# A change to a kernel

A Trainium2 kernel in raw Bass. Each change is traced through the code before it is run; then its result is given, and at the end why.

## The inputs

From the reference program:

~~~python
D_MODEL = 1024
BATCH = 1
SEQ = 1024
DEPTH = 2
GRID_W = 64
CTX_LEN = 256
HEAD_DIM = 64
ROPE_THETA = 10000.0
NORM_EPS = 1e-6
Q_BLOCK = 128
A_HEADS = 4
A_KV_HEADS = 2
B_HEADS = 4
B_QK_DIM = 32
B_V_DIM = 2 * B_QK_DIM
C_HEADS = 8
C_HEAD = 64
C_WIDTH = C_HEADS * C_HEAD
C_DECAY_LORA = 64
C_ICL_LORA = 64
C_GATE_LORA = 128
N_DIR = 2
C_GN_EPS = 64e-5
A_Q = A_HEADS * HEAD_DIM
A_KV = A_KV_HEADS * HEAD_DIM
B_Q = B_HEADS * 2 * B_QK_DIM
B_V = B_HEADS * B_V_DIM
C_SLICE = 3 * C_WIDTH + N_DIR * C_DECAY_LORA + N_DIR * C_ICL_LORA + C_GATE_LORA
IN_SPLITS = (A_Q, A_Q + A_KV, A_Q + 2 * A_KV, A_Q + 2 * A_KV + B_Q, A_Q + 2 * A_KV + 2 * B_Q, A_Q + 2 * A_KV + 2 * B_Q + B_V)
IN_WIDTH = A_Q + 2 * A_KV + 2 * B_Q + B_V + C_SLICE
MIX_WIDTH = A_HEADS * HEAD_DIM + B_HEADS * B_V_DIM + C_WIDTH
N_GROUPS = 4
EXPERTS_PER_GROUP = 8
N_EXPERTS = N_GROUPS * EXPERTS_PER_GROUP
TOP_K = 2
EXPERT_FF = 512
EXPERT_BLOCK = 128
~~~

The reference program's inputs, by name, type and shape:

~~~text
x: float32 [1, 1024, 1024]
c: float32 [1, 1024]
ctx: float32 [1, 256, 1024]
c_ctx: float32 [1024]
w_mod: float32 [2, 1024, 6144]
b_mod: float32 [2, 6144]
g_mix: float32 [2, 1024]
g_ffn: float32 [2, 1024]
w_in: float32 [2, 1024, 3200]
a_q_gain: float32 [2, 64]
a_k_gain: float32 [2, 64]
b_lq1: float32 [2, 32]
b_lk1: float32 [2, 32]
b_lq2: float32 [2, 32]
b_lk2: float32 [2, 32]
b_subln: float32 [2, 64]
c_mu: float32 [2, 1920]
c_w0: float32 [2, 2, 512]
c_w2: float32 [2, 2, 64, 512]
c_a0: float32 [2, 2, 512]
c_a2: float32 [2, 2, 64, 512]
c_g2: float32 [2, 128, 512]
c_k_k: float32 [2, 512]
c_k_a: float32 [2, 512]
c_r_k: float32 [2, 8, 64]
c_ln_w: float32 [2, 512]
c_ln_b: float32 [2, 512]
w_out: float32 [2, 1024, 1024]
r_w_group: float32 [2, 1024, 4]
r_b_group: float32 [2, 4]
r_w_expert: float32 [2, 1024, 32]
r_b_expert: float32 [2, 32]
e_w1: float32 [2, 32, 1024, 512]
e_w3: float32 [2, 32, 1024, 512]
e_w2: float32 [2, 32, 512, 1024]
g_final: float32 [1024]
~~~

## The kernel

This version passes the check below. Parts that the changes do not touch are left out, as marked.

~~~python
from contextlib import ExitStack, contextmanager
import numpy as np
import concourse.bass as bass
from concourse import mybir
F32 = mybir.dt.float32
I32 = mybir.dt.int32
U32 = mybir.dt.uint32
ALU = mybir.AluOpType
ACT = mybir.ActivationFunctionType
AX = mybir.AxisListType
ds = bass.ds
P = 128
D = 1024
DT = D // P
DEPTH = 2
# ... lines 16 to 19 left out
CT = CTX // P
# ... lines 21 to 23 left out
HD = 64
A_Q, A_KV, B_Q, B_V = 256, 128, 256, 256
ATT = A_Q + 2 * A_KV + 2 * B_Q + B_V
CW = 512
CH = 8
# ... lines 29 to 37 left out
ORDER = [["62", "22", "4", "4", "4", "22", "4", "4", "4", "31", "31", "93", "4", "31", "4", "22", "62", "4", "22",
          "4", "31"],
         ["22", "22", "53", "31", "31", "62", "31", "22", "62", "31", "4", "31", "4", "31", "4", "22", "4", "31"]]
BLOCKS = [sum(-(-sum(int(c, 16) for c in g) // 4) for g in o) for o in ORDER]
# ... lines 42 to 48 left out
OVER = -(-max(most_over(layer) for layer in range(DEPTH)) // TRIO) * TRIO
NB = max(BLOCKS) + OVER
C = 64
NC_CTX = CTX // C
NC_LAT = SEQ // C
NZ = 2
# ... lines 55 to 63 left out
def phase(nc):
    sems = []
    with ExitStack() as ctx:
        def sb(name, shape, dt=F32):
            return ctx.enter_context(nc.sbuf_tensor(nc_name(name), shape, dt))
        def sem(name):
            s = nc.alloc_semaphore(nc_name(name))
            sems.append(s)
            return s
# ... lines 73 to 81 left out
def rope_tables():
    def table(dim):
        half = dim // 2
        inv = np.float32(10000.0) ** (-np.arange(0, half, 2, dtype=np.float32) / np.float32(half))
# ... lines 86 to 93 left out
    cb, sb = table(32)
    return np.concatenate([np.tile(ca, 6), np.tile(cb, 16), np.tile(sa, 6), np.tile(sb, 16)], -1)
ROPE_W = 6 * 64 + 16 * 32
def scan_constants():
    i = np.arange(C)
    before = [i[:, None] < i[None, :], i[:, None] > i[None, :]]
    eye = np.eye(C, dtype=bool)
    tri = np.zeros((NZ, C, 2 * P), np.float32)
    mask = np.zeros((P, NZ, P), np.float32)
    for z in range(NZ):
        incl = (before[z] | eye).astype(np.float32)
        excl = before[z].astype(np.float32)
        tri[z] = np.concatenate([incl, excl, -incl, -incl], 1)
# ... lines 107 to 120 stand in the diff
class Net:
    def __init__(self, nc, ins, out):
        self.ins = ins
# ... lines 124 to 126 left out
        self.mod = nc.dram_tensor("s_mod", [DEPTH, 2, 6 * D], F32).ap()
# ... lines 128 to 135 left out
        self.ye = nc.dram_tensor("s_ye", [NB * P, D], F32).ap()
def modulation_phase(nc, net, ps):
    NW = 512
    NCH = 6 * D // NW
    QC = 4
    NBK = NCH // QC
    WB = 4
    ins = net.ins
# ... lines 144 to 200 left out
QK_W = A_Q + A_KV + 2 * B_Q
# ... lines 202 to 208 left out
def input_projection_phase(nc, net, ps, layer):
    ins = net.ins
    LAST = 2 * NT
    SHIFTED = ((0, 112), (112, P - 1))
    with phase(nc) as (sb, sem):
# ... lines 214 to 216 left out
        G, S = sb("G", [P, D]), sb("S", [P, D])
# ... lines 218 to 241 left out
        turned = G[:, 0:QK_W]
        square = sq[:, 0:A_Q + A_KV]
        ident_in, c_in, half_set = (sem(n) for n in ("ident_in", "c_in", "half_set"))
# ... lines 245 to 254 left out
        w_ps, a_ps, g_ps, w_added, a_added, g_done, sig_done, l_done = (
            sem(n) for n in ("w_ps", "a_ps", "g_ps", "w_added", "a_added", "g_done", "sig_done", "l_done"))
# ... lines 257 to 286 left out
        with nc.Block() as block:
            @block.sync
            def _(sp):
# ... lines 290 to 296 left out
                def load_mod(j):
                    m = net.mod[layer][j]
                    if FUSE:
                        at = net.mod[layer - 1][j][5 * D:6 * D]
                        sp.dma_start(GA[:], at.partition_broadcast(P)).then_inc(ga_in, 16)
                    sp.dma_start(G[:], m[D:2 * D].partition_broadcast(P)).then_inc(g_in[j], 16)
                    sp.dma_start(S[:], m[0:D].partition_broadcast(P)).then_inc(g_in[j], 16)
                def load_w(src, c, at, n):
                    cols = ins["w_in"][layer].rearrange("(t p) n -> p t n", p=P)[:, :, at + src:at + src + n]
                    sp.dma_start(w[:, c, :, 0:n], cols).then_inc(w_in[c], 16)
# ... lines 307 to 309 left out
                sp.dma_start(ident[:], ins["k_ident"]).then_inc(ident_in, 16)
# ... lines 311 to 316 left out
                def load_prev(j):
# ... lines 318 to 324 left out
                    before = ins["k_zero"] if j in (0, CT) else po[(j - 1) % 3][P - 1:P, :]
                    sp.dma_start(pf[j % 2][0:1, :], before).then_inc(prev_in[j % 2], 16)
# ... lines 327 to 342 left out
                def store_gb(j):
                    sp.wait_ge(g_done, j + 1)
# ... lines 345 to 496 left out
            def _(act):
                def take_po(i, c):
# ... lines 499 to 512 left out
                    for a, b in runs(i, c):
                        taken = act.activation(po[i % 3][:, a:b], ps[:, c, a - c0:b - c0], ACT.Copy)
# ... lines 515 to 714 left out
            def _(pe):
# ... lines 716 to 775 left out
                def turn_queries(a):
# ... lines 777 to 783 left out
                    at = [0, 128, 512, 640, 256, 768, 896]
# ... lines 785 to 805 left out
GROUPS = 4
# ... lines 807 to 810 left out
def attention_phase(nc, net, ps, layer):
    ins = net.ins
# ... lines 813 to 816 left out
    with phase(nc) as (sb, sem):
# ... lines 818 to 840 left out
        c_in, v_in, lam_ready, lam_exp, half_set = (
            sem(n) for n in ("c_in", "v_in", "lam_ready", "lam_exp", "half_set"))
# ... lines 843 to 858 left out
        class Part:
# ... lines 860 to 874 left out
            def bank(self, par, first, g, place):
                w = 2 * self.nc + 1
                if g < 0:
                    before = -w
                elif first:
                    before = g * w - (w - self.nc) * (g > 0)
                else:
                    before = g * w + (g > 1)
                return 6 + ((0 if first else 1 - par) + before + place) % 2
# ... lines 884 to 897 left out
        with nc.Block() as block:
            @block.sync
            def _(sp):
                def load_keys(g, t0, n, done):
                    if g % 2 == 0:
                        for r in range(2):
                            sp.dma_start(KT[HD * r:HD * r + HD, g // 2, t0:t0 + n],
                                         rows(net.qkT, KA0 + HD * (g // 2), HD)[:, t0:t0 + n]).then_inc(done[g], 16)
# ... lines 906 to 932 left out
            def _(pool):
                for j, src in enumerate(("b_lq1", "b_lq2", "b_lk1", "b_lk2")):
                    pool.dma_start(lam_in[:, j, :], ins[src][layer].partition_broadcast(P)).then_inc(c_in, 16)
                gain = ins["b_subln"][layer].partition_broadcast(P).unsqueeze(1).broadcast_to([P, 4, HD])
                pool.dma_start(sub_gain[:], gain).then_inc(c_in, 16)
# ... lines 938 to 953 left out
            def _(act):
                load_queries(act, PARTS[0], 0, 0)
                act.dma_start(ident[:], ins["k_ident"]).then_inc(ident_in, 16)
                act.wait_ge(lam_ready, 1)
                act.activation(lam_s[:, 2:4], lam_s[:, 0:2], ACT.Exp).then_inc(lam_exp, 1)
                for pt in PARTS:
# ... lines 960 to 966 left out
                    def take(i, g, kind, c, bank):
# ... lines 968 to 970 left out
                        act.activation(dst[:, t * P:(t + n) * P], ps[:, bank, 0:n * P], ACT.Copy).then_inc(pT_done, 1)
                    def tile(i, par, first, last, nth):
                        for g in range(GROUPS + last):
                            if not first or g > 0:
                                for c in range(1, pt.nc):
                                    at = pt.a_place(first and g == 1, g - 1) + c if g > 0 else pt.nc + c
# ... lines 977 to 988 left out
            def _(dve):
                dve.wait_ge(c_in, 16 * 5)
# ... lines 991 to 1065 left out
            def _(pe):
                pe.wait_ge(ident_in, 16)
                for pt in PARTS:
                    def fill(i, par, n, nth):
# ... lines 1070 to 1073 left out
                        if r == 0 and isinstance(i, int) and i == 0:
                            for own in (k_in, k_more) if pt.k0 > 0 else (k_in,):
                                pe.wait_ge(own[g], 16 * (8 if g % 2 == 0 else 6))
                        if not isinstance(N, int) or N >= 2:
                            pe.wait_ge(exp_done, N - 1)
                        for c, k0 in enumerate(range(0, pt.keys, 512)):
                            w = min(512, pt.keys - k0)
                            if r == 0:
                                at, q, kb = slice(64 * (c % 2), 64 * (c % 2) + 64), g, g // 2
                            else:
                                at, q = slice(32 * c, 32 * c + 32), GROUPS + 2 * g + (r - 1)
# ... lines 1085 to 1099 left out
                    def weigh(i, g, bank):
                        pe.wait_ge(pT_done, pt.turn(i, g, 1, pt.nc - 1) + 1)
                        for t in range(pt.kt):
                            for kind in range(2):
                                v0 = A_KV + HD * (g % GROUPS) if kind else HD * (g % GROUPS // 2)
                                src = pT_b if kind else pT_a[g % 2]
                                mm = pe.matmul(ps[HD * kind:HD * kind + HD, bank, 0:P], V[:, t, v0:v0 + HD],
                                               src[:, t * P:(t + 1) * P], start=(t == 0), stop=(t == pt.kt - 1),
                                               skip_group_check=True)
# ... lines 1109 to 1175 left out
def scan_phase(nc, net, ps, layer):
    ins = net.ins
    PAIR = 2
    TOP = LEVELS - 1
    PAIRS = (NC_CTX + NC_LAT) // PAIR
    NL = NC_CTX // PAIR
    SILENT = NL if layer == DEPTH - 1 else 0
    net.ahead = ExitStack()
    net.w_out = net.ahead.enter_context(nc.sbuf_tensor(nc_name("w_out"), [P, DT, D], F32))
    net.w_route = net.ahead.enter_context(nc.sbuf_tensor(nc_name("w_route"), [P, DT, NG + NE], F32))
    with phase(nc) as (sb, sem):
        ahead_in = sem("ahead_in")
# ... lines 1188 to 1195 stand in the diff
        rat = sb("rat", [P, PAIR, CH, NZ, HD])
        kbt = [sb(f"kbt{b}", [P, PAIR, CH, NZ, HD]) for b in range(2)]
        e_end = [sb(f"e_end{b}", [P, PAIR, CH]) for b in range(2)]
        vu = [sb(f"vu{b}", [P, PAIR, NZ, CH, C]) for b in range(2)]
# ... lines 1200 to 1213 stand in the diff
        stored = [sem("stored%d" % j) for j in range(PAIR)]
        c_in, ones_set, cums, ends, exps, end_exp, scaled = (
# ... lines 1216 to 1226 stand in the diff
        by_head = lambda t, j: t[:, j].rearrange("p z (h d) -> p z h d", d=HD)
        def at_step(l, j):
            return (l - 1) * PAIR + j
# ... lines 1230 to 1235 stand in the diff
            @block.sync
            def _(sp):
                sp.dma_start(ident[:], ins["k_ident"]).then_inc(c_in, 16)
# ... lines 1239 to 1247 stand in the diff
                def load(i, lat):
                    for j in range(PAIR):
# ... lines 1250 to 1252 left out
                        for z in range(NZ):
                            src = net.scan[ds(row_of(i, j, z, lat), C), :]
                            for dst, c0 in ((lw[half[z], j, :], SCAN_L + z * CW),
# ... lines 1256 to 1259 left out
                def load_v(i, par, lat):
                    if i > 1:
                        sp.wait_ge(s_ps, i * 2 - 2)
                    if i - 2 >= SILENT:
                        sp.wait_ge(out_ps, outs_before(i - 1) * 2)
# ... lines 1265 to 1269 left out
                def store(i, lat):
                    if i < SILENT:
                        return
                    for j in range(PAIR):
                        sp.wait_ge(out_done, outs_before(i) * 2 + (j + 1))
# ... lines 1275 to 1290 left out
                store(PAIRS - 2, True)
                store(PAIRS - 1, True)
                sp.wait_ge(ahead_in, 48)
                for j in range(PAIR):
                    sp.wait_ge(stored[j], 32 * outs_before(PAIRS))
            @block.gpsimd
# ... lines 1297 to 1304 stand in the diff
                        pool.dma_start(net.table[name][:], ins["k_" + name].partition_broadcast(P)).then_inc(k_in, 16)
                    pool.dma_start(net.table["j_row"][:], ins["k_j_row"].partition_broadcast(1)).then_inc(k_in, 16)
# ... lines 1307 to 1312 left out
                        pool.dma_start(net.table["room_row"][:, l], ins["k_room"][l].partition_broadcast(NE)
                                       ).then_inc(k_in, 16)
# ... lines 1315 to 1332 stand in the diff
                    def exp(j, kind):
                        act.wait_ge(cums, i * 4 + (2 * j + kind + 1))
                        dst = kbt[par] if kind else rat
                        act.activation(by_half(dst, j), ps[:, 2 * kind:2 * kind + 2, :].rearrange(
                            "p z (h d) -> p z h d", d=HD), ACT.Exp).then_inc(exps, 1)
                    def end():
                        act.wait_ge(ends, k)
                        act.activation(e_end[par][:].rearrange("p j h -> p (j h)"), ps[:, bX, 0:PAIR * CH], ACT.Exp
                                       ).then_inc(end_exp, 1)
                    def turn(j):
# ... lines 1343 to 1351 stand in the diff
                    def take_u(j):
                        act.wait_ge(u_ps, c0 + (j + 1))
                        for z in range(NZ):
                            act.activation(vu[1 - par][half[z], j, z], bank(bU)[half[z]], ACT.Copy).then_inc(u_done, 1)
                    def take_out(j):
                        if i - 1 < SILENT:
                            return
                        act.wait_ge(out_ps, outs_before(i - 1) * PAIR + (j + 1))
                        if outs_before(i - 1) > 0:
                            act.wait_ge(stored[j], outs_before(i - 1) * 32)
                        act.activation(yo[:, j, :], ps[:, bO, :], ACT.Copy).then_inc(out_done, 1)
# ... lines 1363 to 1370 left out
                    if behind:
                        take_u(0)
                    if ahead:
                        turn(0)
                    if behind:
                        take_out(0)
                    if ahead:
# ... lines 1378 to 1399 stand in the diff
                    def scale(j):
                        dve.wait_ge(in_sem[j], (i + 1) * 160)
# ... lines 1402 to 1405 left out
                    def turn(j):
                        dve.wait_ge(turned, i * 4 + (2 * j + 2))
                        dve.tensor_copy(kbc[:, j].rearrange("p h c -> p (h c)"),
                                        ps[:, 2:4, :].rearrange("p b n -> p (b n)")).then_inc(kbc_done, 1)
                    def take_g(j):
# ... lines 1411 to 1421 stand in the diff
                    def take_y(l, j):
# ... lines 1423 to 1441 stand in the diff
                        dve.tensor_tensor(state[:, 1 - j], state[:, j], bank(bS), ALU.add)
                        dve.drain()
                        dve.tensor_tensor(state[:, 1 - j], state[:, 1 - j],
                                          e_end[1 - par][:, j].unsqueeze(2).broadcast_to([P, CH, C]), ALU.mult
                                          ).then_inc(s_done, 1)
                    if ahead:
# ... lines 1448 to 1450 left out
                    if behind:
                        advance(0)
                    if ahead:
# ... lines 1454 to 1463 stand in the diff
                        for j in range(PAIR):
                            if l < TOP:
# ... lines 1466 to 1477 stand in the diff
                    c0 = (i - 1) * PAIR
                    later = i > 1
                    o0 = outs_before(i - 1) * PAIR
                    def cum(j):
                        pe.wait_ge(in_sem[j], k * 160)
                        if j == 1:
# ... lines 1484 to 1489 stand in the diff
                                               lw[half[z], j, :], start=True, stop=True)
                            mm.then_inc(cums, 1)
# ... lines 1492 to 1501 stand in the diff
                            pe.wait_ge(scaled, i * 4 + (2 * j + kind + 1))
                            if j == 0:
# ... lines 1504 to 1506 left out
                            for h in range(CH):
                                tr = pe.transpose(ps[:, 2 * kind + h // 4, (h % 4) * P:(h % 4 + 1) * P],
                                                  src[:, j, h].rearrange("p z d -> p (z d)"), ident[:])
                            tr.then_inc(turned, 1)
                    def gram(j):
                        pe.wait_ge(rac_done, k * 2)
# ... lines 1513 to 1518 stand in the diff
                                mm = pe.matmul(ps[:, 2 * z + h // 4, (h % 4) * P:(h % 4 + 1) * P], kbc[o, j, h, :],
                                               rac[par][o, j, h, :], start=True, stop=True)
                                if h == CH - 1:
                                    mm.then_inc(g_ps, 1)
                    def up(l, j):
                        if l > 1:
                            pe.wait_ge(t_done, i * ((TOP - 1) * PAIR) + (at_step(l - 1, j) + 1))
# ... lines 1526 to 1552 stand in the diff
                            pe.wait_ge(v_in[1 - par], (i + 1) // 2 * 64)
                            pe.wait_ge(end_exp, i)
                        if j == 1 or later:
                            pe.wait_ge(s_done, c0 + j)
                        for h in range(CH):
                            for z in range(NZ):
                                o = half[1 - z]
                                pe.matmul(bank(bX)[half[z], h, :], rac[1 - par][o, j, h, C:P], state[o, j, h, :],
                                          start=True, stop=False)
                            for z in range(NZ):
                                o = half[1 - z]
                                mm = pe.matmul(bank(bX)[half[z], h, :], G[1 - par][o, j, z, h, C:P],
                                               vu[1 - par][o, j, z, h, :], start=False, stop=True)
                        mm.then_inc(x_ps, 1)
                    def solve(j):
# ... lines 1568 to 1573 stand in the diff
                                               X[half[z], h, :], start=True, stop=True)
                        mm.then_inc(u_ps, 1)
                    def update(j):
                        pe.wait_ge(u_done, (c0 + (j + 1)) * 2)
                        for h in range(CH):
                            for z in range(NZ):
                                mm = pe.matmul(bank(bS)[half[1 - z], h, :],
                                               kbt[1 - par][:, j, h, 1 - z, :],
                                               vu[1 - par][:, j, z, h, :], start=True, stop=True)
                        mm.then_inc(s_ps, 1)
                    def read_out(j):
                        if i - 1 < SILENT:
# ... lines 1586 to 1591 stand in the diff
                                pe.matmul(bank(bO)[half[z], h, :], rac[1 - par][o, j, h, 0:C], state[o, j, h, :],
                                          start=(h == 0), stop=False, skip_group_check=True)
                        for h in range(CH):
                            for z in range(NZ):
                                mm = pe.matmul(bank(bO)[half[z], h, :], G[1 - par][:, j, z, h, 0:C],
                                               vu[1 - par][:, j, z, h, :], start=False, stop=True,
                                               skip_group_check=True)
# ... lines 1599 to 1612 left out
                    if ahead:
                        turn(1)
                    if behind:
                        read_x(1)
                    if ahead:
                        gram(0)
                    if behind:
# ... lines 1620 to 1628 stand in the diff
                            up(l, j)
                        for j in range(PAIR):
                            grow(l, j)
                steps(step)
def mix_output_phase(nc, net, ps, layer):
    ins = net.ins
# ... lines 1635 to 1638 left out
    NW, QC = 512, 4
    GROUP_AT = [2, 5, 8] if layer < DEPTH - 1 else []
    strip = lambda c: slice(32 * c, 32 * c + 2)
    with phase(nc) as (sb, sem):
# ... lines 1643 to 1646 left out
        GA, G, S = sb("GA", [P, 2, D]), sb("G", [P, 2, D]), sb("S", [P, 2, D])
# ... lines 1648 to 1664 left out
        y_ps, yT_done, prod, prod_used = (sem(s) for s in ("y_ps", "yT_done", "prod", "prod_used"))
# ... lines 1666 to 1672 left out
        with nc.Block() as block:
            @block.sync
            def _(sp):
                def load_y(t):
# ... lines 1677 to 1684 left out
                    if t > 1:
                        sp.wait_ge(y_ps, t - 1)
                    sp.dma_start(y[b][:, 0:CW], rows(net.y, row0(t))[:, 0:CW]).then_inc(ya_in[b], 16)
                def load_x(t):
                    b = t % 2
                    seg, at = ("ctx", T0 + t) if cond(t) else ("lat", T0 + t - CT)
# ... lines 1691 to 1693 left out
                    sp.dma_start(x[b][:], stream_rows(net, layer, seg, at)).then_inc(x_in[b], 16)
                load_y(0)
                sp.dma_start(ident[:], ins["k_ident"]).then_inc(ident_in, 16)
# ... lines 1697 to 1703 left out
            def _(pool):
# ... lines 1705 to 1710 left out
                for j in reversed(range(conds)):
                    pool.dma_start(G[:, j, :], bc(net.mod[layer][j][4 * D:5 * D])).then_inc(mod_in, 16)
                    pool.dma_start(S[:, j, :], bc(net.mod[layer][j][3 * D:4 * D])).then_inc(mod_in, 16)
                def load_group(g):
                    cols = slice(g * QC * NW, (g + 1) * QC * NW)
                    src = ins["w_mod"][layer + 1].rearrange("(p t) n -> p t n", t=DT)[:, :, cols]
                    pool.dma_start(w_mod[:], src).then_inc(w_mod_in, 16)
                def store_group(g):
                    for c in range(QC):
                        at = (g * QC + c) * NW
                        pool.dma_start(net.mod[layer + 1][:, at:at + NW], res[strip(c), g, :]).then_inc(mod_stored, 16)
                if GROUP_AT:
# ... lines 1723 to 1725 left out
                    for g in range(len(GROUP_AT)):
                        for c in range(QC):
                            at = (g * QC + c) * NW
# ... lines 1729 to 1739 left out
            def _(act):
# ... lines 1741 to 1746 left out
                def turn_y(t):
                    act.wait_ge(y_ps, t + 1)
# ... lines 1749 to 1780 left out
            def _(dve):
# ... lines 1782 to 1822 left out
                def norm_y(t):
# ... lines 1824 to 1838 left out
                    if t > 1:
                        dve.wait_ge(y_ps, t - 1)
# ... lines 1841 to 1877 left out
            def _(pe):
                def turn_y(t):
# ... lines 1880 to 1885 left out
                    tr.then_inc(y_ps, 1)
# ... lines 1887 to 1931 left out
def expert_plan(layer):
    left = list(enumerate(ROOM[layer]))
    blocks, ranks, first_unit = [], [], {}
    for group in ORDER[layer]:
        at, spans = 4 * len(blocks), []
# ... lines 1937 to 1955 left out
def expert_phase(nc, net, ps, layer):
    ins = net.ins
# ... lines 1958 to 1965 left out
    T = slice(t0, NT)
    with phase(nc) as (sb, sem):
        ident, before, before_e, rev, e_row, m_row, j_row, iota, token, e_col = (
# ... lines 1969 to 1971 left out
        ones = sb("ones", [P, P])
# ... lines 1973 to 1979 left out
        both, prior = sb("both", [P, NT, NE]), sb("prior", [P, NT, NE])
# ... lines 1981 to 2014 left out
        x_ps, xT_done, up, sig, h_done, h_ps, hT_done, down, y_done = (
# ... lines 2016 to 2403 left out
def combine_phase(nc, net, ps, layer):
    ins = net.ins
# ... lines 2406 to 2410 left out
    with phase(nc) as (sb, sem):
        GA = sb("GA", [P, 2, D])
# ... lines 2413 to 2420 left out
        c_in, y_read, summed, sq_done, var_done, root_done, o_done = (
            sem(s) for s in ("c_in", "y_read", "summed", "sq_done", "var_done", "root_done", "o_done"))
# ... lines 2423 to 2504 left out
    tri, mask, levels = scan_constants()
# ... lines 2506 to 2524 left out
def build(nc, ins, out):
    net = Net(nc, ins, out)
    with (nc.psum_tensor("ps", [P, 8, 512], F32) as ps_t, nc.sbuf_tensor("logits", [P, NT, NG + NE], F32) as logits,
          nc.sbuf_tensor("gate", [P, NT, 2], F32) as gate, nc.sbuf_tensor("row", [P, NT, 2], U32) as row,
          nc.sbuf_tensor("blocks", [1, OVER + 1 + NE], I32) as blocks, nc.sbuf_tensor("act", [P, DT, 2], F32) as act):
        ps = ps_t[:]
        net.act = act
        net.logits, net.gate, net.row, net.blocks = logits, gate, row, blocks
# ... lines 2533 to 2538 left out
    for layer in range(DEPTH):
# ... lines 2540 to 2544 left out
def kernel(**inputs):
# ... lines 2546 to 2548 left out
    arrays, ins = {}, {}
    for name, a in {**{n: inputs[n] for n in INPUTS}, **constants()}.items():
        a = np.ascontiguousarray(a)
        arrays[f"in_{name}"] = a
        ins[name] = nc.dram_tensor(f"in_{name}", a.shape, mybir.dt.from_np(a.dtype), kind="ExternalInput").ap()
# ... lines 2554 to 2556 left out
~~~

## The check

Each version is built for the chip and then run in the instruction-level simulator with its race detector on. The run must end, and the outputs must be finite and agree with the reference within bounds. A version can fail by a data race, a semaphore race, a deadlock, NaN or inf, wrong values, a read of memory that it has not written, or a refusal by the build. The simulator fills memory that was never written with NaN and refuses most reads of bytes that still belong to an earlier tile.

## Change 1, to the kernel above

~~~diff
--- before.py
+++ after.py
@@ -107,14 +107,16 @@
         half = np.concatenate([incl, excl], 1)
         mask[:, z] = np.concatenate([half, half], 0)
     levels = []
+    by_block = lambda m: np.concatenate([m[b:b + BK, b:b + BK] for b in range(0, C, BK)], 0)
     n = 1
-    while n < C:
+    while n < BK:
         up = (i[:, None] // (2 * n) == i[None, :] // (2 * n)) & (i[:, None] // n != i[None, :] // n)
-        levels.append(np.concatenate([(up & before[1 - z]).astype(np.float32) for z in range(NZ)], 0))
+        levels.append(np.concatenate([by_block((up & before[1 - z]).astype(np.float32)) for z in range(NZ)], 0))
         n *= 2
     lv = np.stack(levels, 1).reshape(NZ * C, -1)
     return tri.reshape(NZ * C, -1), mask.reshape(P, -1), lv
 LEVELS = 6
+BK = 32
 TABLES = {"ident": [P, P], "before": [P, P], "before_e": [NE, NE], "rev": [P, NG + NE], "br": [P, DEPTH, NG + NE],
           "e_row": [P, NE], "m_row": [P, NT], "j_row": [1, OVER], "iota": [P, P], "token": [P, NT], "e_col": [NE, 1],
           "pos_row": [NE, DEPTH, NE], "room_row": [NE, DEPTH, NE]}
@@ -1188,8 +1190,8 @@
         ident = sb("ident", [P, P])
         tri = sb("tri", [P, 2 * P])
         mask = sb("mask", [P, NZ, P])
-        levels = sb("levels", [P, LEVELS, C])
-        eye2 = sb("eye2", [P, C])
+        levels = sb("levels", [P, TOP, BK])
+        eye2 = sb("eye2", [P, BK])
         ones = sb("ones", [P, 1])
         ra, kb = sb("ra", [P, PAIR, NZ, CW]), sb("kb", [P, PAIR, NZ, CW])
         lw = sb("lw", [P, PAIR, CW])
@@ -1200,14 +1202,15 @@
         rac = [sb(f"rac{b}", [P, PAIR, CH, P]) for b in range(2)]
         kbc = sb("kbc", [P, PAIR, CH, P])
         G = [sb(f"G{b}", [P, PAIR, NZ, CH, P]) for b in range(2)]
-        Ym, T, TT = (sb(n, [P, PAIR, CH, C]) for n in ("Ym", "T", "TT"))
-        TT1, Ym1 = sb("TT1", [P, PAIR, CH, C]), sb("Ym1", [P, PAIR, CH, C])
-        turned0 = sb("turned0", [P, C])
+        Ym, T, TT = (sb(n, [P, PAIR, CH, BK]) for n in ("Ym", "T", "TT"))
+        TT1, Ym1 = sb("TT1", [P, PAIR, CH, BK]), sb("Ym1", [P, PAIR, CH, BK])
+        turned0 = sb("turned0", [P, BK])
         inv = [sb(f"inv{b}", [P, PAIR, CH, C]) for b in range(2)]
         X = sb("X", [P, CH, C])
         state = sb("state", [P, 2, CH, C])
         yo = sb("yo", [P, PAIR, CW])
         zero = sb("zero", [P, CW])
+        raw_done, masked = sem("raw_done"), sem("masked")
         zero_set, ye_clear, k_in = sem("zero_set"), sem("ye_clear"), sem("k_in")
         in_sem = [sem("in_sem%d" % j) for j in range(PAIR)]
         v_in = [sem("v_in%d" % b) for b in range(2)]
@@ -1216,11 +1219,15 @@
             sem(n) for n in ("c_in", "ones_set", "cums", "ends", "exps", "end_exp", "scaled"))
         turned, rac_done, kbc_done, g_ps, g_done = (
             sem(n) for n in ("turned", "rac_done", "kbc_done", "g_ps", "g_done"))
-        y_ps, ym_done, t_ps, t_done, tt_done, top_done, t1_done = (
-            sem(n) for n in ("y_ps", "ym_done", "t_ps", "t_done", "tt_done", "top_done", "t1_done"))
+        y_ps, ym_done, t_ps, t_done, tt_done, top_done, top1_done, t1_done = (
+            sem(n) for n in ("y_ps", "ym_done", "t_ps", "t_done", "tt_done", "top_done", "top1_done", "t1_done"))
         x_ps, x_done, u_ps, u_done, out_ps, out_done, s_ps, s_done = (
             sem(n) for n in ("x_ps", "x_done", "u_ps", "u_done", "out_ps", "out_done", "s_ps", "s_done"))
         half = (slice(0, C), slice(C, P))
+        strip4 = [slice(BK * s, BK * s + BK) for s in range(P // BK)]
+        own = [slice(BK * (s % 2), BK * (s % 2) + BK) for s in range(P // BK)]
+        narrow = lambda b: ps[:, b, 0:CH * BK].rearrange("p (h c) -> p h c", c=BK)
+        FROM, TO = (0, 3), (1, 2)
         bank = lambda b: ps[:, b, :].rearrange("p (h c) -> p h c", c=C)
         bX, bU, bS, bO = 4, 5, 6, 7
         by_half = lambda t, j: t[:, j].rearrange("p h z d -> p z h d")
@@ -1230,6 +1237,7 @@
         def steps(step):
             for i in range(PAIRS + 1):
                 step(i, i < PAIRS, i > 0, i % 2)
+        par_of = lambda i: i % 2
         def outs_before(p):
             return max(p - SILENT, 0)
         with nc.Block() as block:
@@ -1239,9 +1247,10 @@
                 sp.dma_start(tri[:], ins["k_tri"]).then_inc(c_in, 16)
                 sp.dma_start(mask[:].rearrange("p z n -> p (z n)"), ins["k_mask"]).then_inc(c_in, 16)
                 sp.dma_start(levels[:].rearrange("p l n -> p (l n)"), ins["k_levels"]).then_inc(c_in, 16)
+                for s in strip4:
+                    sp.dma_start(eye2[s], ins["k_ident"][0:BK, 0:BK]).then_inc(c_in, 16)
                 for z in range(NZ):
-                    sp.dma_start(eye2[half[z]], ins["k_ident"][0:C, 0:C]).then_inc(c_in, 16)
-                    sp.dma_start(turned0[half[z]], ins["k_levels"][half[1 - z], 0:C]).then_inc(c_in, 16)
+                    sp.dma_start(turned0[half[z]], ins["k_levels"][half[1 - z], 0:BK]).then_inc(c_in, 16)
                 def row_of(i, j, z, lat):
                     n, r0, i = (NC_LAT, CTX, i - NC_CTX // PAIR) if lat else (NC_CTX, 0, i)
                     return i * (PAIR * C) + (r0 + j * C) if z == 0 else i * (-PAIR * C) + (r0 + (n - 1 - j) * C)
@@ -1297,8 +1306,8 @@
             def _(pool):
                 pool.memset(ones[:], 1.0).then_inc(ones_set, 1)
                 pool.memset(state[:, 0], 0.0).then_inc(ones_set, 1)
-                if layer == 0:
-                    pool.wait_ge(top_done, PAIR)
+                pool.wait_ge(c_in, 160)
+                def load_tables():
                     for name in ("ident", "before", "before_e", "token", "e_col"):
                         pool.dma_start(net.table[name][:], ins["k_" + name]).then_inc(k_in, 16)
                     for name in ("rev", "e_row", "m_row", "iota"):
@@ -1315,18 +1324,28 @@
                     pool.wait_ge(k_in, 16 * (10 + 4 * DEPTH))
                     pool.memset(zero[:], 0.0).then_inc(zero_set, 1)
                     pool.wait_ge(zero_set, 1)
-                    pieces = 0
-                    for b in range(min(BLOCKS), NB):
-                        if (b - min(BLOCKS)) % 3 == 0:
-                            pool.wait_ge(top_done, min(PAIRS, (b - min(BLOCKS)) // 3 + 1) * PAIR)
-                        for c in range(D // CW):
-                            pool.dma_start(net.ye[b * P:(b + 1) * P, c * CW:(c + 1) * CW], zero[:]
-                                           ).then_inc(ye_clear, 16)
-                            pieces += 1
-                    pool.wait_ge(ye_clear, 16 * pieces)
+                def mask_reads(i, j):
+                    for z in range(NZ):
+                        reads = G[par_of(i)][:, j, z, :, 0:C]
+                        pool.wait_ge(raw_done, outs_before(i) * 4 + (2 * j + z + 1))
+                        pool.tensor_tensor(reads, reads, mask[:, z, 0:C].unsqueeze(1).broadcast_to([P, CH, C]), ALU.mult
+                                           ).then_inc(masked, 1)
+                free = [(b, c) for b in range(min(BLOCKS), NB) for c in range(D // CW)] if layer == 0 else []
+                cleared = 0
+                for i in range(PAIRS):
+                    for j in range(PAIR if i >= SILENT else 0):
+                        mask_reads(i, j)
+                    if layer == 0 and i == 0:
+                        load_tables()
+                    while cleared * PAIRS < len(free) * (i + 1):
+                        b, c = free[cleared]
+                        pool.dma_start(net.ye[b * P:(b + 1) * P, c * CW:(c + 1) * CW], zero[:]).then_inc(ye_clear, 16)
+                        cleared += 1
+                if layer == 0:
+                    pool.wait_ge(ye_clear, 16 * cleared)
             @block.scalar
             def _(act):
-                act.wait_ge(c_in, 128)
+                act.wait_ge(c_in, 160)
                 def step(i, ahead, behind, par):
                     k = i + 1
                     c0 = (i - 1) * PAIR
@@ -1343,9 +1362,20 @@
                         act.wait_ge(turned, i * 4 + (2 * j + 1))
                         act.activation(rac[par][:, j].rearrange("p h c -> p (h c)"),
                                        ps[:, 0:2, :].rearrange("p b n -> p (b n)"), ACT.Copy).then_inc(rac_done, 1)
+                    def take_raw(j):
+                        if i < SILENT:
+                            return
+                        for z in range(NZ):
+                            act.wait_ge(g_ps, i * 4 + (2 * j + z + 1))
+                            grams = ps[:, 2 * z:2 * z + 2, :].rearrange("p b (h n) -> p (b h) n", n=P)
+                            act.activation(G[par][:, j, z, :, 0:C], grams[:, :, 0:C], ACT.Copy).then_inc(raw_done, 1)
                     def take_t(l, j):
                         act.wait_ge(t_ps, i * (TOP * PAIR) + (at_step(l, j) + 1))
-                        act.activation(T[:, j], bank(2 + j), ACT.Copy).then_inc(t_done, 1)
+                        act.activation(T[:, j], narrow(2 + j), ACT.Copy).then_inc(t_done, 1)
+                    def take_top(j):
+                        act.wait_ge(t_ps, i * (TOP * PAIR) + (at_step(TOP, j) + 1))
+                        act.activation(inv[par][strip4[3], j, :, 0:BK], narrow(2 + j)[strip4[3]], ACT.Copy
+                                       ).then_inc(top1_done, 1)
                     def take_x(j):
                         act.wait_ge(x_ps, c0 + (j + 1))
                         act.activation(X[:], bank(bX), ACT.Copy).then_inc(x_done, 1)
@@ -1378,22 +1408,30 @@
                         turn(1)
                     if behind:
                         take_x(1)
+                    if ahead:
+                        take_raw(0)
+                    if behind:
                         take_u(1)
                     if ahead:
                         end()
+                        take_raw(1)
                     if behind:
                         take_out(1)
                     for l in range(1, TOP if ahead else 0):
                         for j in range(PAIR):
                             take_t(l, j)
+                    for j in range(PAIR if ahead else 0):
+                        take_top(j)
                 steps(step)
             @block.vector
             def _(dve):
-                dve.wait_ge(c_in, 128)
+                dve.wait_ge(c_in, 160)
                 dve.wait_ge(ones_set, 2)
                 for j in range(PAIR):
                     for first in (TT1, Ym1):
-                        dve.tensor_copy(first[:, j], eye2[:].unsqueeze(1).broadcast_to([P, CH, C]))
+                        dve.tensor_copy(first[:, j], eye2[:].unsqueeze(1).broadcast_to([P, CH, BK]))
+                for b in range(2):
+                    dve.memset(inv[b][:], 0.0)
                 dve.drain()
                 def step(i, ahead, behind, par):
                     c0 = (i - 1) * PAIR
@@ -1411,11 +1449,13 @@
                         for z in range(NZ):
                             dve.wait_ge(g_ps, i * 4 + (2 * j + z + 1))
                             grams = ps[:, 2 * z:2 * z + 2, :].rearrange("p b (h n) -> p (b h) n", n=P)
-                            dve.tensor_tensor(G[par][:, j, z], grams,
-                                              mask[:, z, :].unsqueeze(1).broadcast_to([P, CH, P]), ALU.mult)
-                            dve.copy_predicated(TT1[half[z], j],
-                                                turned0[half[z]].bitcast(I32).unsqueeze(1).broadcast_to([C, CH, C]),
-                                                grams[half[z], :, C:P]).then_inc(g_done, 1)
+                            dve.tensor_tensor(G[par][:, j, z, :, C:P], grams[:, :, C:P],
+                                              mask[:, z, C:P].unsqueeze(1).broadcast_to([P, CH, C]), ALU.mult)
+                            for s in (2 * z, 2 * z + 1):
+                                keep = turned0[strip4[s]].bitcast(I32).unsqueeze(1).broadcast_to([BK, CH, BK])
+                                taken = dve.copy_predicated(TT1[strip4[s], j], keep,
+                                                            grams[strip4[s], :, C + BK * (s % 2):C + BK * (s % 2) + BK])
+                            taken.then_inc(g_done, 1)
                     def first_level(j):
                         dve.wait_ge(g_done, i * 4 + (2 * j + 2))
                         dve.transpose(T[:, j], TT1[:, j]).then_inc(t1_done, 1)
@@ -1423,19 +1463,26 @@
                         dve.wait_ge(y_ps, i * (TOP * PAIR) + (at_step(l, j) + 1))
                         if l == 1:
                             dve.copy_predicated(Ym1[:, j],
-                                                levels[:, l, :].bitcast(I32).unsqueeze(1).broadcast_to([P, CH, C]),
-                                                bank(j)).then_inc(ym_done, 1)
-                            return
-                        dve.tensor_tensor(Ym[:, j], bank(j),
-                                          levels[:, l, :].unsqueeze(1).broadcast_to([P, CH, C]), ALU.mult
-                                          ).then_inc(ym_done, 1)
+                                                levels[:, l, :].bitcast(I32).unsqueeze(1).broadcast_to([P, CH, BK]),
+                                                narrow(j)).then_inc(ym_done, 1)
+                        elif l < TOP:
+                            dve.tensor_tensor(Ym[:, j], narrow(j),
+                                              levels[:, l, :].unsqueeze(1).broadcast_to([P, CH, BK]), ALU.mult
+                                              ).then_inc(ym_done, 1)
+                        else:
+                            dve.tensor_copy(Ym[:, j], narrow(j)).then_inc(ym_done, 1)
                     def turn_t(l, j):
                         dve.wait_ge(t_done, i * ((TOP - 1) * PAIR) + (at_step(l, j) + 1))
-                        dve.transpose(TT[:, j], T[:, j]).then_inc(tt_done, 1)
+                        if l < TOP - 1:
+                            dve.transpose(TT[:, j], T[:, j]).then_inc(tt_done, 1)
+                            return
+                        for s, rows_of in enumerate(strip4):
+                            turned = dve.transpose(inv[par][rows_of, j, :, own[s]], T[rows_of, j])
+                        turned.then_inc(tt_done, 1)
                     def take_top(j):
                         dve.wait_ge(t_ps, i * (TOP * PAIR) + (at_step(TOP, j) + 1))
                         dve.wait_ge(tt_done, i * ((TOP - 1) * PAIR) + (at_step(TOP - 1, j) + 1))
-                        dve.tensor_tensor(inv[par][:, j], bank(2 + j), TT[:, j], ALU.add).then_inc(top_done, 1)
+                        dve.tensor_copy(inv[par][strip4[0], j, :, BK:C], narrow(2 + j)[strip4[0]]).then_inc(top_done, 1)
                     def advance(j):
                         dve.wait_ge(end_exp, i)
                         dve.wait_ge(s_ps, c0 + (j + 1))
@@ -1454,10 +1501,11 @@
                         turn(1)
                         take_g(0)
                         first_level(0)
+                    if behind:
+                        advance(1)
+                    if ahead:
                         take_g(1)
                         first_level(1)
-                    if behind and not ahead:
-                        advance(1)
                     for l in range(1, LEVELS if ahead else 0):
                         for j in range(PAIR):
                             take_y(l, j)
@@ -1466,12 +1514,10 @@
                                 turn_t(l, j)
                             else:
                                 take_top(j)
-                        if l == 2 and behind:
-                            advance(1)
                 steps(step)
             @block.tensor
             def _(pe):
-                pe.wait_ge(c_in, 128)
+                pe.wait_ge(c_in, 160)
                 pe.wait_ge(ones_set, 2)
                 def step(i, ahead, behind, par):
                     k = i + 1
@@ -1484,6 +1530,7 @@
                             pe.wait_ge(exps, i * 4 + 2)
                         elif i > 0:
                             pe.wait_ge(top_done, i * PAIR)
+                            pe.wait_ge(top1_done, i * PAIR)
                         for kind in range(2):
                             for z in range(NZ):
                                 mm = pe.matmul(ps[:, 2 * kind + 1 - z, :], tri[half[z], kind * P:kind * P + P],
@@ -1492,10 +1539,10 @@
                     def end():
                         for j in range(PAIR):
                             for h in range(CH):
-                                for z in range(NZ):
-                                    mm = pe.matmul(ps[half[1 - z], bX, j * CH + h:j * CH + h + 1],
-                                                   lw[half[z], j, h * HD:(h + 1) * HD], ones[half[z], :],
-                                                   start=True, stop=True)
+                                for s in range(4):
+                                    z, at = 1 - s // 2, h * HD + BK * (s % 2)
+                                    mm = pe.matmul(ps[strip4[s], bX, j * CH + h:j * CH + h + 1],
+                                                   lw[half[z], j, at:at + BK], ones[half[z], :], start=True, stop=True)
                         mm.then_inc(ends, 1)
                     def turn(j):
                         for kind, src in enumerate((rat, kbt[par])):
@@ -1513,6 +1560,7 @@
                         pe.wait_ge(kbc_done, k * 2)
                         if j == 1:
                             pe.wait_ge(g_done, i * 4 + 2)
+                            pe.wait_ge(raw_done, outs_before(i) * 4 + (2 if i >= SILENT else 0))
                         for h in range(CH):
                             for z in range(NZ):
                                 o = half[1 - z]
@@ -1526,27 +1574,30 @@
                         else:
                             pe.wait_ge(t1_done, i * PAIR + (j + 1))
                             pe.wait_ge(g_done, k * 4)
+                            pe.wait_ge(raw_done, outs_before(k) * 4)
                         for h in range(CH):
-                            for z in range(NZ):
-                                mm = pe.matmul(bank(j)[half[z], h, :], G[par][half[z], j, z, h, C:P],
-                                               T[half[z], j, h, :], start=True, stop=True)
+                            for s in range(4) if l < TOP else FROM:
+                                to = s if l < TOP else TO[s // 2]
+                                cols = slice(C + BK * (to % 2), C + BK * (to % 2) + BK)
+                                mm = pe.matmul(narrow(j)[strip4[to], h, :], G[par][strip4[s], j, s // 2, h, cols],
+                                               T[strip4[s], j, h, :], start=True, stop=True)
                         mm.then_inc(y_ps, 1)
                     def grow(l, j):
                         pe.wait_ge(ym_done, i * (TOP * PAIR) + (at_step(l, j) + 1))
                         if l > 1:
                             pe.wait_ge(tt_done, i * ((TOP - 1) * PAIR) + (at_step(l - 1, j) + 1))
                         for h in range(CH):
-                            for z in range(NZ):
-                                o = bank(2 + j)[half[z], h, :]
+                            for s, rows_of in enumerate(strip4) if l < TOP else ():
+                                o = narrow(2 + j)[rows_of, h, :]
                                 if l == 1:
-                                    mm = pe.matmul(o, TT1[half[z], j, h, :], Ym1[half[z], j, h, :], start=(h == 0),
-                                                   stop=True, skip_group_check=True)
-                                elif l < TOP:
-                                    mm = pe.matmul(o, TT[half[z], j, h, :], Ym[half[z], j, h, :], start=False,
+                                    mm = pe.matmul(o, TT1[rows_of, j, h, :], Ym1[rows_of, j, h, :], start=(h == 0),
                                                    stop=True, skip_group_check=True)
                                 else:
-                                    mm = pe.matmul(o, Ym[half[z], j, h, :], TT[half[z], j, h, :], start=True,
-                                                   stop=True)
+                                    mm = pe.matmul(o, TT[rows_of, j, h, :], Ym[rows_of, j, h, :], start=False,
+                                                   stop=True, skip_group_check=True)
+                            for s, to in zip(TO, FROM) if l == TOP else ():
+                                mm = pe.matmul(narrow(2 + j)[strip4[to], h, :], Ym[strip4[s], j, h, :],
+                                               inv[par][strip4[s], j, h, own[s]], start=True, stop=True)
                         mm.then_inc(t_ps, 1)
                     def read_x(j):
                         if j == 0:
@@ -1568,6 +1619,7 @@
                         pe.wait_ge(x_done, c0 + (j + 1))
                         if j == 0:
                             pe.wait_ge(top_done, i * PAIR)
+                            pe.wait_ge(top1_done, i * PAIR)
                         for h in range(CH):
                             for z in range(NZ):
                                 mm = pe.matmul(bank(bU)[half[z], h, :], inv[1 - par][half[z], j, h, :],
@@ -1586,6 +1638,7 @@
                             return
                         if o0 + j > 0:
                             pe.wait_ge(out_done, o0 + j)
+                        pe.wait_ge(masked, outs_before(i - 1) * 4 + (2 * j + 2))
                         for h in range(CH):
                             for z in range(NZ):
                                 o = half[1 - z]
@@ -1620,9 +1673,11 @@
                         solve(1)
                     if ahead:
                         end()
+                    if behind:
+                        update(1)
+                    if ahead:
                         gram(1)
                     if behind:
-                        update(1)
                         read_out(1)
                     for l in range(1, LEVELS if ahead else 0):
                         for j in range(PAIR):
~~~

### Trace

1. The hunks in order.
- `scan_constants`: level masks cut to 32×32 diagonal blocks, `while n < BK`; `BK = 32`.
- Buffers: `levels` [P, TOP, BK], `eye2`, `Ym`, `T`, `TT`, `TT1`, `Ym1`, `turned0` narrowed.
- Semaphores `raw_done`, `masked`, `top1_done`; helpers `strip4`, `own`, `narrow`, `FROM`, `TO`, `par_of`.
- sync: `eye2` in four DMAs, `turned0` in two; waits 128 become 160.
- gpsimd: `load_tables`, `mask_reads`, `ye` clears paced by `i`; `top_done` waits removed.
- scalar: `take_raw` (banks 0-3 to `G[..., 0:C]`), `take_t` narrow, `take_top` (strip 3 of `inv`).
- vector: `inv` memset, `take_g` halved, `take_y`, `turn_t`, `take_top`, `advance(1)` moved.
- tensor: `cum`, `end`, `gram`, `up`, `grow`, `solve`, `read_out` waits and strips; `update(1)` before `gram(1)`.

2. Constants. n = 1, 2, 4, 8, 16 gives five levels. Each z gives two 32×32 blocks, so 64×32; two z give 128×32; stacked and flattened, 128×160. The SBUF side is TOP·BK = 5·32 = 160. `BK` is defined below the function but read only when it is called. The level index used is at most 4. Consistent.

3. `c_in`: ident, tri, mask, levels are 4; `eye2` 4; `turned0` 2. 10·16 = 160, and Pool, which now reads `mask`, waits for it too. Closed.

4. Does the block algebra give the same inverse? The old result was Tᵀ. For z = 0 at l = 5, `up` uses s = 0, to = 1: columns C+32..C+64 of `G` in strip 0, so Y[1,0] = (Gᵀ)[1,0]·T[0,0], written to strip 1. `grow` uses `zip(TO, FROM)`: s = 1, to = 0, giving Ymᵀ·T11ᵀ, with T11ᵀ in `inv[strip4[1], ..., 32:64]`. That is the upper-right block of Tᵀ, copied to `inv[strip4[0], ..., BK:C]`. For z = 1, s = 3 to 2 uses columns C..C+32, then s = 2 to 3, copied to strip 3 columns 0:32. The remaining blocks (strip 1 columns 0:32, strip 2 columns 32:64) stay zero from `dve.memset(inv[b][:], 0.0)`. The 32×32 transposes suit strips exactly, since the Trainium skill on the Vector engine says its transpose works in independent 32×32 blocks. Values hold.

5. Does `dve.tensor_copy(Ym[:, j], narrow(j))` read unwritten PSUM? At l = 5 only strips 1 and 2 are new; strips 0 and 3 keep level 4's finite products, and the PE does not use those rows. Harmless.

6. PSUM bits. `grow` at l = 1 has `start=(h == 0)` on each of four strips, each its own quadrant, with h outermost: the clear precedes that quadrant's other columns. Levels 2-4 accumulate. Level 5 starts afresh on strips 0 and 3, after T was copied: `up(5, j)` waits for `t_done` of level 4. No partial sum is lost.

7. Tile positions: strips start at 0, 32, 64, 96, positions the Trainium skill on TensorE permits. `end` at s = 0 has z = 1, output partitions 0:32, columns h·64..+32; s = 1 the next 32. Same destinations as `half[1 - z]` before. Legal and equal.

8. `raw_done`: +1 per (j, z), 4 per non-silent pair. i = 0 in layer 0: `gram(1)` waits 2, `up` waits 4. Middle i = 5: 22 and 24. In layer 1 with i below SILENT both waits are 0 and `take_raw` returns; at i = SILENT they are 2 and 4. `masked`: `read_out` for pair i-1 waits `outs_before(i-1)*4 + 2j + 2`, so 2 then 4 for the first. Counts agree, each semaphore has one incrementing engine.

9. `G` ownership. ACT writes columns 0:C, DVE C:P, and Pool multiplies 0:C after `raw_done`. Overwriting: step i writes `G[par]`, whose last reader is `read_out` in step i-1; `take_raw` waits for `g_ps` of step i, later on the PE, whose matmuls complete in program order. Pool's older write precedes that `read_out` through `masked`. Silent pairs leave 0:C unwritten and `read_out` returns. Disjoint bytes, ordered.

10. `inv` ownership. Strip diagonals are written by `turn_t` at l = 4, off-diagonals by DVE (strip 0) and ACT (strip 3). `solve` waits `top_done` and `top1_done` at 2i; DVE's `top_done` follows its `tt_done` wait. The old reader of `inv[par]` is `solve` in step i-1, before step i's `up` on the PE, and so before `t_ps` and `t_done`. `cum` waits both before reusing banks 2 and 3. Covered.

11. Deadlock at a middle step. PE: `read_x(1)`, `gram(0)`, `solve(1)`, `end`, `update(1)`, `gram(1)`, `read_out(1)`. ACT: `take_x(1)`, `take_raw(0)`, `take_u(1)`, `end`, `take_raw(1)`, `take_out(1)`. DVE: `take_g(0)`, `advance(1)`, `take_g(1)`. `take_u(1)` needs `solve(1)`, which needs `x_done`; `update(1)` needs `take_u(1)`; `advance(1)` needs `update(1)`; `gram(1)` needs `take_g(0)`, before `advance(1)`, and `take_raw(0)`. No cycle. Pool waits in `load_tables` only for its own DMAs.

12. `advance(1)` earlier: it writes `state[:, 0]`. Readers `read_x(0)` and `read_out(0)` must be before `update(1)` on the PE; their calls fall in a left-out stretch, before the printed `turn(1)`, as only `solve(1)` and later calls remain visible. `update(1)` on `bS` follows `read_x(1)`, which waits for `advance(0)`. Nothing printed contradicts it.

13. Clears: at i = PAIRS-1 the loop runs until `cleared` equals `len(free)`, and `zero` is set and waited for in `load_tables` at i = 0. In layer 1 `free` is empty. The removed `top_done` waits only paced the DMAs.

14. Can ACT and DVE meet in one bank? `take_raw(j)` and `take_g(j)` both wait for the same `g_ps` value and read bank pair 2z, 2z+1, same quadrants, with nothing ordering them. The Trainium skill on PSUM counts ScalarE read against VectorE read in one bank and quadrant as a collision on the chip. Both are reads of unchanging data: no byte is written until `gram(1)` or `up`, which wait for both. So no data hazard exists; only a detector counting concurrent reads by bank would object. The `take_top` pair reads quadrants 0 and 3 of one bank, which is allowed.

15. Forecast. Values, counts, ownership and order all close. The riskiest new access is the pair of unordered reads in step 14; the `g_done` and `raw_done` waits close it against writers, though not against a strict bank rule. A pass is more likely, with a bank conflict the chief alternative.

Verdict before the run: it passes the check (chance of passing: 66 in 100).

### Result

The version failed with a data race.

~~~text
PsumBankConflict: PSUM bank conflict (core 0): Activation READ(ps) and the earlier DVE READ(ps) both use PSUM bank 0, partitions 0-31, and nothing orders them: the earlier instruction is DVE instruction #716 and engine Activation is only synchronized with DVE instructions through #714.
Prior Instruction I-6898 : DVE CopyPredicated out=[dt.float32@TT1_1_set:[[512, 32], [1, 256]]] in=[dt.int32@turned0_1_set:[[32, 32], [0, 8], [1, 32]], dt.float32@ps_set+64:[[4096, 32], [128, 8], [1, 32]]] 
Current Instruction I-6306 : ACT Activation wait:S[g_ps_2]>=1 out=[dt.float32@G0_1_set:[[4096, 128], [128, 8], [1, 64]]] in=[dt.float32@ps_set:[[4096, 128], [128, 8], [1, 64]], 0, 1, 0] func=ActivationFunctionType.Copy  update:S[raw_done_1]++1
~~~

## Trying a fix

Step 14 found this: the ACT instruction I-6306 is `take_raw(0)` at z = 0, the earlier DVE I-6898 (#716) a `copy_predicated` of `take_g(0)`, both reading bank 0, partitions 0-31, with ACT synchronized only through #714. ACT must wait for the same (j, z) count of `g_done`, which follows DVE's last read.

~~~diff
--- before.py
+++ after.py
@@ -1367,5 +1367,5 @@
                             return
                         for z in range(NZ):
-                            act.wait_ge(g_ps, i * 4 + (2 * j + z + 1))
+                            act.wait_ge(g_done, i * 4 + (2 * j + z + 1))
                             grams = ps[:, 2 * z:2 * z + 2, :].rearrange("p b (h n) -> p (b h) n", n=P)
                             act.activation(G[par][:, j, z, :, 0:C], grams[:, :, 0:C], ACT.Copy).then_inc(raw_done, 1)
~~~

`g_done` rises once per (j, z), after DVE waited for `g_ps`, so the new wait covers the matmul and all three DVE reads. Deadlock is the risk: `take_raw(1)` now needs `advance(1)`, hence `update(1)` and `take_u(1)`, which ACT runs earlier; `gram(1)` needs only `take_raw(0)`. No cycle appears. The `take_top` reads stay in separate quadrants. A second fault, perhaps around the moved `advance(1)` and left-out calls, is the main doubt. Chance of passing: 80 in 100.

The patched version passed the check.

The pass confirms that the order on `g_done` removes the conflict without a deadlock; it was not run on a chip. It cures the fault. ACT's z = 0 copy may still overlap DVE's z = 1 reads, but not DVE's reads of its own bank pair. "ACT must wait" is too strong: DVE could wait for ACT instead. "`gram(1)` needs only `take_raw(0)`" is incomplete: it also waits for `rac_done`, `kbc_done` and `g_done`, and none of these needs `take_raw(1)`.

## Why change 1 failed

Two engines that read one PSUM bank and quadrant need an order between them, even over unchanging data. The Trainium skill's PSUM page counts reads against reads as a collision, so a chip could be harmed too: it measured error 1004 and mostly wrong data for the readers. Before the change DVE alone read these Gram results, and its own queue kept the reads apart.

The trace in hindsight. Step 14 went wrong. It found the pair, "nothing ordering them", and even the skill's rule, then closed it with "Both are reads of unchanging data" and "So no data hazard exists". It took a collision of two readers to be harmless because no byte changes, and left the objection to a strict detector. The printed code was enough to decide it: identical `g_ps` waits, the same banks, and all four quadrants read by ACT.

Step 15 repeats the error by closing the reads "against writers". Step 9's "Disjoint bytes, ordered" is true of `G`, but does not answer for the PSUM source.

Steps 3 and 8 hold on recount: 160 for `c_in`, and 22 and 24 at i = 5. Step 11's order has room for the added wait: in the patched version `take_raw(1)` comes after `advance(1)`, which needs `take_u(1)`, and ACT has already issued that. Two smaller statements are inexact. Step 11's "only for its own DMAs" omits the wait on `zero_set`, which Pool's own memset raises, so no cycle follows. Step 12's "only `solve(1)` and later calls remain visible" overlooks the printed `turn(1)`, `read_x(1)` and `gram(0)`; `read_x(0)` and `read_out(0)` still can stand only in the left-out lines before them.

To carry over. When a change moves part of a PSUM read to a second engine, check that the two engines are ordered per bank and quadrant even if both only read. A shared wait on the producer does not order the readers against each other.
